# A change to a kernel

A Trainium2 kernel in Tile. Each change is traced through the code before it is run; then its result is given, and at the end why.

## The inputs

From the reference program:

~~~python
D_MODEL = 1024
BATCH = 1
SEQ = 1024
DEPTH = 1
N_MIXERS = 3
RMS_EPS = 1e-6
BLOCK = 128
NEG = -1e30
SWA_HEAD_DIM = 64
SWA_HEADS = D_MODEL // SWA_HEAD_DIM
SWA_KV_HEADS = SWA_HEADS // 8
SWA_GROUP = SWA_HEADS // SWA_KV_HEADS
WINDOW = 128
SB_HEAD_DIM = 64
SB_HEADS = D_MODEL // SB_HEAD_DIM
RET_QK_DIM = 256
RET_HEADS = D_MODEL // RET_QK_DIM
RET_V_DIM = 2 * RET_QK_DIM
D_FF = 4 * D_MODEL
N_A = len(range(0, DEPTH, N_MIXERS))
N_B = len(range(1, DEPTH, N_MIXERS))
N_C = len(range(2, DEPTH, N_MIXERS))
kernel_name = "hybrid_swa_stickbreak_retnet_trunk"
_drawn_inputs = setup_inputs
def setup_inputs(seed: int = 0) -> dict:
    key = jax.random.key(seed)
    ks = jax.random.split(key, 16)
    def dense(k, shape):
        return jax.random.normal(k, shape, jnp.float32) * (shape[-2] ** -0.5)
    def gain(k, shape):
        return 1.0 + 0.02 * jax.random.normal(k, shape, jnp.float32)
    swa_qkv_dim = (SWA_HEADS + 2 * SWA_KV_HEADS) * SWA_HEAD_DIM
    ret_in_dim = 2 * RET_HEADS * RET_QK_DIM + 2 * RET_HEADS * RET_V_DIM
    return {
        "x": jax.random.normal(ks[0], (BATCH, SEQ, D_MODEL), jnp.float32),
        "attn_norm": gain(ks[1], (DEPTH, D_MODEL)),
        "mlp_norm": gain(ks[2], (DEPTH, D_MODEL)),
        "final_norm": gain(ks[3], (D_MODEL,)),
        "swa_w_qkv": dense(ks[4], (N_A, D_MODEL, swa_qkv_dim)),
        "swa_sinks": 0.5 * jax.random.normal(ks[5], (N_A, SWA_HEADS), jnp.float32),
        "swa_w_o": dense(ks[6], (N_A, SWA_HEADS * SWA_HEAD_DIM, D_MODEL)),
        "sb_w_qkv": dense(ks[7], (N_B, D_MODEL, 3 * SB_HEADS * SB_HEAD_DIM)),
        "sb_w_o": dense(ks[8], (N_B, SB_HEADS * SB_HEAD_DIM, D_MODEL)),
        "ret_w_in": dense(ks[9], (N_C, D_MODEL, ret_in_dim)),
        "ret_w_o": dense(ks[10], (N_C, RET_HEADS * RET_V_DIM, D_MODEL)),
        "mlp_w_up": dense(ks[11], (DEPTH, D_MODEL, D_FF)),
        "mlp_w_down": dense(ks[12], (DEPTH, D_FF, D_MODEL)),
    }
def setup_inputs(seed=0):
    import zlib
    import numpy as np
    out = dict(_drawn_inputs(seed))
    spreads = {}
    factors = {'attn_norm': 5.903, 'mlp_norm': 8.462, 'final_norm': 26.979, 'swa_sinks': 82.082}
    for name, (base, spread) in spreads.items():
        noise = np.random.default_rng([zlib.crc32(name.encode()), seed]).standard_normal(out[name].shape)
        drawn = base * np.exp(spread * noise) if base else spread * noise
        out[name] = __import__('jax').numpy.asarray(drawn.astype(out[name].dtype))
    for name, factor in factors.items():
        out[name] = (out[name] * factor).astype(out[name].dtype)
    return out
~~~

## The kernel

This version passes the check below. Parts that the changes do not touch are left out, as marked.

~~~python
import numpy as np
import concourse.bass as bass
import concourse.tile as tile
from concourse import mybir
F32 = mybir.dt.float32
F32R = mybir.dt.float32r
I32 = mybir.dt.int32
AF = mybir.ActivationFunctionType
ALU = mybir.AluOpType
AX = mybir.AxisListType
PSUM = bass.MemoryType.PSUM
P = 128
T = 1024
DM = 1024
KT = DM // P
H = 16
HD = 64
NB = T // P
DFF = 4096
NG = DFF // (2 * P)
EPS = 1e-6
WARM = 9
Q0 = 4
RATE = 5.05
SCALE = HD ** -0.5
class Ordered:
    def __init__(self, tc, engine):
        self.tc, self.engine, self.ordered, self.prev = tc, engine, False, None
    def __getattr__(self, name):
        method = getattr(self.engine, name)
        def emit(*args, **kw):
            ins = method(*args, **kw)
            if self.ordered and self.prev is not None:
                self.tc.add_manual_dep(
                    ins.ins, self.prev,
                    mybir.DependencyInfo(mybir.DependencyClass.NoSync, mybir.DependencyReason.DATA), reason="order")
            self.prev = ins.ins.name if self.ordered else None
            return ins
        return emit
class Item:
    def __init__(self, first, second):
        self.steps = [first, second] if first else [second]
    def run(self):
        while self.steps:
            self.steps.pop(0)()
def trunk(tc, xT, gains, wqkv, wo, wup, wdn, bias_d, sinks_d, ident_d, mask_d, outT):
    nc = tc.nc
    v, s, g, pe = (Ordered(tc, e) for e in (nc.vector, nc.scalar, nc.gpsimd, nc.tensor))
    const = tc.alloc_tile_pool(name="const", bufs=1)
    big = tc.alloc_tile_pool(name="big", bufs=1)
    pmm = tc.alloc_tile_pool(name="pmm", bufs=2, space=PSUM)
    def atile(dt, name):
        return big.tile([P, 1024], dt, tag="A", name=name, bufs=16)
    def qtile(dt, name):
        return big.tile([P, 1024], dt, tag="Q", name=name, bufs=8)
    def otile(dt, name):
        return big.tile([P, 1024], dt, tag="O", name=name, bufs=6)
    def wtile(dt, name):
        return big.tile([P, 1024], dt, tag="W", name=name, bufs=6)
    def rtile(name):
        return big.tile([P, 1024], F32, tag="R", name=name, bufs=3)
    def mmtile(name):
        return pmm.tile([P, 512], F32, tag="mm", name=name)
    ident = const.tile([P, P], F32, name="ident")
    ones = const.tile([P, P], F32, name="ones")
    mask = const.tile([P, P], I32, name="mask")
    gn = const.tile([P, 3, KT], F32, name="gn")
    sinks = const.tile([P, KT, 4], F32, name="sinks")
    rq = const.tile([P, NB], F32, name="rq")
    eps = const.tile([P, 1], F32, name="eps")
    v.memset(ones, 1.0)
    v.memset(eps, EPS)
    tiny = []
    def mm(out, lhsT, rhs, start, stop, **kw):
        pe.matmul(out, lhsT=lhsT, rhs=rhs, start=start, stop=stop, **kw)
        if tiny:
            tiny.pop(0)()
    def tr(out, in_):
        pe.transpose(out, in_, ident)
    def wsplit(raw, hi, lo, sl):
        s.copy(hi[:, sl], raw[:, sl])
        v.tensor_tensor(lo[:, sl], raw[:, sl], hi[:, sl].bitcast(F32), op=ALU.subtract)
    def wload(src, alloc, name):
        raw = rtile(f"{name}_r")
        nc.sync.dma_start(raw, src)
        hi = alloc(F32R, f"{name}_h")
        lo = alloc(F32R, f"{name}_l")
        wsplit(raw, hi, lo, slice(0, 1024))
        return hi, lo
    def mm3(ps, w, x, sl, first, last):
        wh, wl = w
        xh, xl = x
        mm(ps, wh, xh[:, sl], first, False)
        mm(ps, wh, xl[:, sl], False, False)
        mm(ps, wl, xh[:, sl], False, last)
    def wsl(w, i):
        return w[0][:, i * P:(i + 1) * P], w[1][:, i * P:(i + 1) * P]
    def colsum(ps, sq, n, first, last):
        for b in range(n):
            mm(ps[:, b:b + 1], sq[:, b * P:(b + 1) * P], ones[:, 0:1], first and b == 0, last and b == n - 1,
               skip_group_check=True)
    def rstd(ps, n, name):
        st = const.tile([P, 4, NB], F32, tag="st", name=f"{name}_st", bufs=3)
        var, y0, b_, y = (st[:, i, 0:n] for i in range(4))
        s.activation(y, ps[:, 0:n], AF.Sqrt, bias=eps, scale=1.0 / DM)
        v.tensor_scalar(var, ps[:, 0:n], 1.0 / DM, EPS, op0=ALU.mult, op1=ALU.add)
        v.reciprocal(y0, y)
        v.tensor_tensor(b_, y0, y0, op=ALU.mult)
        v.scalar_tensor_tensor(b_, b_, -0.5, var, op0=ALU.mult, op1=ALU.mult)
        v.scalar_tensor_tensor(y, b_, 1.5, y0, op0=ALU.add, op1=ALU.mult)
        return y
    def diag(rn, b0, n, dg):
        v.tensor_tensor(dg[:, 0:n * P].rearrange("p (b c) -> p b c", b=n), ident.unsqueeze(1).to_broadcast([P, n, P]),
                        rn[:, b0:b0 + n].unsqueeze(2).to_broadcast([P, n, P]), op=ALU.mult)
    def bcast(n, ps, dg):
        mm(ps[:, 0:n * P], ones, dg[:, 0:n * P], True, True)
    att = tc.alloc_tile_pool(name="att", bufs=1)
    patt = tc.alloc_tile_pool(name="patt", bufs=1, space=PSUM)
    pe.ordered = True
    s.activation(rq, ones[:, 0:NB], AF.Square)
    warm = patt.tile([P, 512], F32, tag="pt", name="warm")
    for i in range(WARM):
        mm(warm[:, 0:P], ones, ones, True, True)
    def small(tag, name):
        return patt.tile([P, 512], F32, tag=tag, name=name)
    xg = []
    psk = patt.tile([P, 4, 256], F32, tag="S", name="psk", bufs=2)
    psv = patt.tile([P, 4, 256], F32, tag="S", name="psv", bufs=2)
    psk = psk.rearrange("p a b -> p (a b)")
    psv = psv.rearrange("p a b -> p (a b)")
    ssq, rbc = otile(F32, "ssq"), otile(F32, "rbc")
    HALVES = (slice(0, 512), slice(512, 1024))
    wkv = [(rtile(f"{n}_r"), wtile(F32R, f"{n}_h"), wtile(F32R, f"{n}_l")) for n in ("wk", "wv")]
    def kvpart(i, sl):
        raw, hi, lo = wkv[i]
        nc.sync.dma_start(raw[:, sl], wqkv[8 + i][:, sl])
        wsplit(raw, hi, lo, sl)
    xr = [qtile(F32, f"xr{k}") for k in range(KT)]
    sqs = {0: ssq}
    def squares(k):
        if k:
            sqs[k] = big.tile([P, 1024], F32, tag="PP", name=f"sq{k}", bufs=4)
        s.activation(sqs[k], xr[k], AF.Square)
        if 0 < k < 5:
            g.tensor_tensor(ssq, ssq, sqs[k], op=ALU.add)
        if k > 5:
            v.tensor_tensor(sqs[5], sqs[5], sqs[k], op=ALU.add)
        if k == KT - 1:
            v.tensor_tensor(ssq, ssq, sqs[5], op=ALU.add)
    n1_ps = small("pt", "n1_ps")
    rn = None
    for k in range(KT):
        xh = atile(F32R, f"xh{k}")
        xl = atile(F32R, f"xl{k}")
        for sl in HALVES if k == 0 else (slice(0, 1024),):
            nc.sync.dma_start(xr[k][:, sl], xT[:, k, sl])
            if k == 0 and sl.start == 0:
                nc.sync.dma_start(gn, gains)
                kvpart(0, slice(0, 256))
            s.activation(xh[:, sl], xr[k][:, sl], AF.Copy, scale=gn[:, 0, k:k + 1])
            v.scalar_tensor_tensor(xl[:, sl], xr[k][:, sl], gn[:, 0, k:k + 1], xh[:, sl].bitcast(F32),
                                   op0=ALU.mult, op1=ALU.subtract)
        for ka, sl in ((1, slice(256, 512)), (2, slice(512, 1024))):
            if k == ka:
# ... lines 165 to 168 left out
        if k == 3:
            nc.sync.dma_start(ident, ident_d)
            nc.sync.dma_start(mask, mask_d)
            nc.sync.dma_start(sinks, sinks_d)
        if k > 1:
            squares(k - 2)
        xg.append((xh, xl))
        if k == KT - 1:
            squares(k - 1)
            squares(k)
        for ps, w in ((psk, wkv[0]), (psv, wkv[1])):
            for sl in HALVES:
                mm3(ps[:, sl], wsl(w[1:], k), xg[k], sl, k == 0, k == KT - 1)
            if k == KT - 1 and rn is None:
                colsum(n1_ps, ssq, NB, True, True)
                rn = rstd(n1_ps, NB, "n1")
    qst, o_t, live, wts = {}, {}, {}, {}
    VV, KH, KL, h = [], [], [], []
    evq, prq, later = [], [], []
    mask_b = mask.unsqueeze(1).to_broadcast([P, 4, P])
    jobs = [("q", m) for m in range(KT)] + [("o", mp) for mp in range(4)]
    def item(queue, first, second):
        it = Item(first, second)
        queue.append(it)
        return it
    def misc(n, any_=True):
        while later:
            it = later.pop(0)
            if it.steps:
                it.steps.pop(0)()
        while n and (evq or (any_ and prq)):
            it = (evq or prq).pop(0)
            if it.steps:
                it.steps.pop(0)()
                later.append(it)
                n -= 1
    def flush(items):
        for it in items:
            it.run()
    def prepare(j):
        if j >= len(jobs) or j in wts:
            return
        kind, m = jobs[j]
        raw = rtile(f"w{j}_r")
        nc.sync.dma_start(raw, wqkv[m] if kind == "q" else wo[0, m])
        hi, lo = wtile(F32R, f"w{j}_h"), wtile(F32R, f"w{j}_l")
        wts[j] = (hi, lo, [item(
            prq, lambda sl=sl: s.copy(hi[:, sl], raw[:, sl]),
            lambda sl=sl: v.tensor_tensor(lo[:, sl], raw[:, sl], hi[:, sl].bitcast(F32), op=ALU.subtract))
            for sl in HALVES])
# ... lines 219 to 252 left out
                    def hi_part(ps=ps, sl=sl, a=a, b=b):
                        s.copy(a[0:64, sl], ps[0:64])
                        s.copy(b[64:128, sl], ps[64:128])
                    def lo_part(ps=ps, sl=sl, a=a, b=b):
                        v.tensor_tensor(a[64:128, sl], ps[0:64], a[0:64, sl].bitcast(F32), op=ALU.subtract)
                        v.tensor_tensor(b[0:64, sl], ps[64:128], b[64:128, sl].bitcast(F32), op=ALU.subtract)
# ... lines 259 to 266 left out
    def fill(n):
        for _ in range(n):
            if next(filler, 0) == 0:
                return False
        return True
    def u_sinks(u):
        pr, b = divmod(u, 4)
        if b == 0:
            bias = att.tile([P, 2, P], F32, tag="bias", name=f"bias{pr}", bufs=2)
            nc.sync.dma_start(bias, bias_d[pr])
            live["bias", pr] = bias
        t = att.tile([P, 4, P + 1], F32, tag="t", name=f"t{u}", bufs=4)
        sm = att.tile([P, 3, 4], F32, tag="sm", name=f"sm{u}", bufs=4)
        live["t", u], live["sm", u] = t, sm
        g.tensor_copy(t[:, :, P:P + 1], sinks[:, pr].unsqueeze(2))
        if b == 0:
            g.memset(t[:, 0:2, 0:P], -1e30)
    def u_scores(u):
        pr, b = divmod(u, 4)
        kg = pr // 4
        S = patt.tile([P, 4, 256], F32, tag="S", name=f"S{u}", bufs=2)
# ... lines 288 to 298 left out
    def u_take(u):
        b = u % 4
        S, tm = live["S", u], live["t", u][:, :, 0:P]
        if b:
            s.copy(tm, S[:, :, 0:P])
            v.copy_predicated(tm, mask_b, S[:, :, P:2 * P])
        else:
            s.copy(tm[:, 2:4], S[:, 2:4, 0:P])
            v.copy_predicated(tm[:, 0:2], mask_b[:, 0:2], S[:, 0:2, 0:P])
            v.copy_predicated(tm[:, 2:4], mask_b[:, 2:4], S[:, 2:4, P:2 * P])
    def u_bias(u):
        pr, b = divmod(u, 4)
        tm = live["t", u][:, :, 0:P]
        for bl in range(2):
            n = 2 * b + bl
            v.scalar_tensor_tensor(tm[:, 2 * bl:2 * bl + 2], tm[:, 2 * bl:2 * bl + 2], rq[:, n:n + 1],
                                   live["bias", pr], op0=ALU.mult, op1=ALU.add)
    def u_max(u):
        v.tensor_reduce(live["sm", u][:, 0], live["t", u], axis=AX.X, op=ALU.max, negate=True)
    def u_exp(u, slots):
        t, sm = live["t", u], live["sm", u]
        for i in slots:
            s.activation(t[:, i], t[:, i], AF.Exp, bias=sm[:, 0, i:i + 1], accum_out=sm[:, 1, i:i + 1])
    def u_norm(u):
        tm, sm = live["t", u][:, :, 0:P], live["sm", u]
        v.reciprocal(sm[:, 2], sm[:, 1])
        g.tensor_tensor(tm, tm, sm[:, 2].unsqueeze(2).to_broadcast([P, 4, P]), op=ALU.mult)
    def u_transpose(u):
        t = live["t", u]
        pt = patt.tile([P, 512], F32, tag="pt", name=f"pt{u}")
        for i in range(4):
            tr(pt[:, i * P:(i + 1) * P], t[:, i, 0:P])
        live["pt", u] = pt
    def u_split(u):
        pt = live["pt", u]
        hl = att.tile([P, 2, 512], F32R, tag="hl", name=f"hl{u}", bufs=2)
        live["hl", u] = hl
        s.copy(hl[:, 0], pt)
        v.tensor_tensor(hl[:, 1], pt, hl[:, 0].bitcast(F32), op=ALU.subtract)
    def u_masks(u):
        hl = live["hl", u]
        cp = []
        for nm_, co, op_ in (("cur", 1, ALU.is_ge), ("prv", -1, ALU.is_gt)):
            m_ = big.tile([P, 1024], F32R, tag="PP", name=f"{nm_}{u}", bufs=4).rearrange("p (a c) -> p a c", a=2)
            g.affine_select(out=m_.rearrange("p a (h q) -> p (a h) q", h=4),
                            in_=hl.bitcast(F32).rearrange("p a (h q) -> p (a h) q", h=4),
                            pattern=[[0, 8], [co, P]], compare_op=op_, fill=0.0,
                            base=0, channel_multiplier=-co)
            cp.append(m_)
        live["cp", u] = cp
    def u_values(u):
# ... lines 350 to 352 left out
        pv = patt.tile([P, 2, 2, P], F32, tag="pv", name=f"pv{u}")
# ... lines 354 to 363 left out
    def u_low(u):
        pv = live["pv", u]
        c = att.tile([P, 256], F32, tag="c", name=f"c{u}", bufs=2).rearrange("p (a q) -> p a q", a=2)
        live["c", u] = c
        s.copy(c[0:64], pv[64:128, :, 0])
        s.copy(c[64:128], pv[0:64, :, 1])
    def u_sum(u):
        pv, c = live["pv", u], live["c", u]
        for hd in range(2):
            rows = slice(hd * 64, hd * 64 + 64)
            v.tensor_tensor(c[rows], pv[rows, :, hd], c[rows], op=ALU.add)
    def u_high(u):
        pr, b = divmod(u, 4)
        if b == 0:
            alloc = otile if pr < 3 else ktile if pr == 3 else wtile if pr == 4 else atile
            o_t[pr] = (alloc(F32R, f"oh{pr}"), alloc(F32R, f"ol{pr}"))
        s.copy(o_t[pr][0][:, b * 256:b * 256 + 256], live["c", u].rearrange("p a q -> p (a q)"))
    def u_rest(u):
        pr, b = divmod(u, 4)
        hi, lo = (x[:, b * 256:b * 256 + 256] for x in o_t[pr])
        v.tensor_tensor(lo, live["c", u].rearrange("p a q -> p (a q)"), hi.bitcast(F32), op=ALU.subtract)
    def ktile(dt, name):
        return big.tile([P, 1024], dt, tag="K", name=name, bufs=4)
# ... lines 387 to 390 left out
    for hf in range(2):
        diag(rn, hf * 4, 4, dg1[hf])
    v.tensor_scalar(rq, rn, SCALE, None, op0=ALU.mult)
# ... lines 394 to 396 left out
    for hf in range(2):
        ps = small(("pv", "pt")[hf], f"n1_{hf}")
# ... lines 399 to 401 left out
    def kprep(kg, queue):
        kh = big.tile([P, 1024], F32R, tag="K", name=f"kh{kg}", bufs=4)
        kl = big.tile([P, 1024], F32R, tag="K", name=f"kl{kg}", bufs=4)
        src = slice(kg * 64, kg * 64 + 64)
        oth = slice(64 - kg * 64, 128 - kg * 64)
        def one(sl):
            s.copy(kh[src, sl], kf[src, sl])
            s.copy(kh[oth, sl], kh[src, sl].bitcast(F32))
        def two(sl):
            v.tensor_tensor(kl[src, sl], kf[src, sl], kh[src, sl].bitcast(F32), op=ALU.subtract)
            v.tensor_copy(kl[oth, sl], kl[src, sl].bitcast(F32))
# ... lines 413 to 415 left out
    def vprep(n):
        ps = small(("pt", "pv")[n % 2], f"vt{n}")
        tr(ps[:, 0:P], vT[:, n * P:(n + 1) * P])
        vv = att.tile([P, 2, 2, 64], F32R, name=f"vv{n}")
        pv_ = ps[:, 0:P].rearrange("p (g d) -> p g d", g=2)
        s.activation(vv[:, :, 0], pv_, AF.Copy, scale=rn[:, n:n + 1])
        v.scalar_tensor_tensor(vv[:, :, 1], pv_, rn[:, n:n + 1], vv[:, :, 0].bitcast(F32),
                               op0=ALU.mult, op1=ALU.subtract)
        VV.append(vv)
# ... lines 425 to 430 left out
    NU = 4 * KT
# ... lines 432 to 443 left out
        on = lambda u: 0 <= u < NU
# ... lines 445 to 488 left out
    mlp = tc.alloc_tile_pool(name="mlp", bufs=1)
    dram = tc.alloc_tile_pool(name="dram", bufs=1, space=bass.MemoryType.DRAM)
    pml = tc.alloc_tile_pool(name="pml", bufs=1, space=PSUM)
    BANKS = {"X": 3, "Z": 1, "Y": 2}
    def bank(tag, name):
        if tag == "mm":
            return mmtile(name)
        return pml.tile([P, 512], F32, tag=tag, name=name, bufs=BANKS[tag])
    def pptile(dt, name):
        return big.tile([P, 1024], dt, tag="PP", name=name, bufs=4)
    def two(tile_):
        return tile_.rearrange("p (a c) -> p a c", a=2)
    def temp(name):
        return mlp.tile([P, 2, 512], F32, tag="t4", name=name, bufs=6)
    def sqtile(name):
        return mlp.tile([P, 512], F32, tag="sq", name=name, bufs=4)
    def split1(src, alloc, name):
        t = two(alloc(F32R, name))
        s.copy(t[:, 0], src)
        v.tensor_tensor(t[:, 1], src, t[:, 0].bitcast(F32), op=ALU.subtract)
        return t[:, 0], t[:, 1]
    def split2(src, alloc, name):
        hi, lo = two(alloc(F32R, f"{name}_h")), two(alloc(F32R, f"{name}_l"))
        s.copy(hi, src)
        v.tensor_tensor(lo, src, hi.bitcast(F32), op=ALU.subtract)
        return [(hi[:, i], lo[:, i]) for i in range(2)]
    def mm3b(ps, w, x, c, first, last):
        (wh, wl), (xh, xl) = w, x
        c = slice(c * P, c * P + P)
        mm(ps, wh[:, c], xh, first, False, skip_group_check=True)
        mm(ps, wh[:, c], xl, False, False, skip_group_check=True)
        mm(ps, wl[:, c], xh, False, last, skip_group_check=True)
    hd = [dram.tile([P, T], F32, name=f"hd{m}") for m in range(KT)]
    hid = [[dram.tile([P, 2, 512], F32, name=f"hid{i}_{gg}") for gg in range(NG // 2)] for i in range(7)]
    stat = {}
    def stat_part(hf, i, n=3):
        if i == 0:
            stat["ps", hf] = bank("Y", f"n2s{hf}")
        ps, sq = stat["ps", hf], stat["sq", hf][i]
        for b in range(4):
            tiny.append(lambda b=b: pe.matmul(
                ps[:, b:b + 1], lhsT=sq[:, b * P:(b + 1) * P], rhs=ones[:, 0:1], start=i == 0 and b == 0,
                stop=i == n - 1 and b == 3, skip_group_check=True))
    def stat_sum(hf):
        while tiny:
            tiny.pop(0)()
        rn2 = rstd(stat["ps", hf], 4, f"n2_{hf}")
        dg = sqtile(f"dg2_{hf}")
        diag(rn2, 0, 4, dg)
        stat["dg", hf] = dg
    def stat_bcast(hf):
        ps = bank("Y", f"n2b{hf}")
        bcast(4, ps, stat.pop(("dg", hf)))
        return ps
    def square(m, hf):
        sl = HALVES[hf]
        sq = sqtile(f"sq2_{m}_{hf}")
        s.activation(sq, h[m][:, sl], AF.Square)
        parts = stat.setdefault(("sq", hf), [])
        if m in (0, 6, 7):
            parts.append(sq)
        else:
            g.tensor_tensor(parts[0], parts[0], sq, op=ALU.add)
    x1, x2, XP = [], [], {}
    def scaled(out, i, hf, rb):
        for e in range(2):
            m = 2 * i + e
            ins = v.scalar_tensor_tensor(out[:, e], h[m][:, HALVES[hf]], gn[:, 1, m:m + 1], rb,
                                         op0=ALU.mult, op1=ALU.mult)
        return ins
    def his(src, alloc, name):
        hi, lo = two(alloc(F32R, f"{name}_h")), two(alloc(F32R, f"{name}_l"))
        s.copy(hi, src)
        def los():
            v.tensor_tensor(lo, src, hi.bitcast(F32), op=ALU.subtract)
            return [(hi[:, i], lo[:, i]) for i in range(2)]
        return los
    def first_half(i, rb):
        xt = temp(f"x1_{i}")
        scaled(xt, i, 0, rb)
        x1.append(xt)
        return his(xt, qtile, f"xb{i}")
    def stored(i, hf):
        for m in (2 * i, 2 * i + 1):
            nc.sync.dma_start(hd[m][:, HALVES[hf]], h[m][:, HALVES[hf]])
    def second_half(i, rb):
        for m in (2 * i, 2 * i + 1):
            hm = h[m][:, HALVES[1]]
            v.scalar_tensor_tensor(hm, hm, gn[:, 1, m:m + 1], rb, op0=ALU.mult, op1=ALU.mult)
    def t_sums(i):
        ta = (temp if i < 2 else lambda n: two(atile(F32, n)))(f"ta{i}")
        v.tensor_tensor(ta[:, 1], h[2 * i][:, HALVES[1]], x1[i][:, 0], op=ALU.subtract)
        v.tensor_tensor(ta[:, 0], h[2 * i + 1][:, HALVES[1]], ta[:, 1], op=ALU.subtract)
        return ta
    def t3_sum(i):
        v.tensor_tensor(x1[i][:, 0], TA[i][:, 0], x1[i][:, 0], op=ALU.subtract)
    def t4_sum(i):
        v.tensor_tensor(x1[i][:, 1], x1[i][:, 1], TA[i][:, 0], op=ALU.subtract)
    def b22_split(i):
        XP["b22", i] = split1(h[2 * i + 1][:, HALVES[1]], atile if i else ktile, f"xc{i}")
    def ring(tags):
        n = [0]
        def alloc(dt, name):
            n[0] += 1
            return tags[(n[0] - 1) % len(tags)](dt, name)
        return alloc
    def ring_up():
        W, O = [wtile], [otile]
        return ring(W * 2 + O * 2 + [ktile, atile] + W * 4 + O * 2)
    WU = {}
    def up_first(p, alloc):
        raw = two(rtile(f"wu{p}a"))
        nc.sync.dma_start(raw, wup[p, 0])
        WU["a11", p], WU["a12", p] = split2(raw, alloc, f"wa{p}")
        return raw
    SUM = {}
    def up_sums(p, raw, alloc):
        if raw is None:
            raw = two(rtile(f"wu{p}c"))
            nc.sync.dma_start(raw, wup[p, 0])
        rw = two(rtile(f"wu{p}b"))
        nc.sync.dma_start(rw, wup[p, 1])
        sa, sb = alloc(f"sa{p}"), alloc(f"sb{p}")
        g.tensor_tensor(sb[:, 0], raw[:, 0], rw[:, 0], op=ALU.subtract)
        g.tensor_tensor(sa[:, 0], rw[:, 1], sb[:, 0], op=ALU.subtract)
        g.tensor_tensor(sa[:, 1], rw[:, 0], rw[:, 1], op=ALU.add)
        g.tensor_tensor(sb[:, 1], raw[:, 1], sa[:, 0], op=ALU.subtract)
        SUM[p] = rw, sa, sb
    def up_splits(p):
        rw, sa, sb = SUM.pop(p)
        WU["s2", p], WU["s1", p] = split2(sa, walloc, f"ws{p}")
        WU["a22", p] = split1(rw[:, 1], walloc, f"wb{p}")
        WU["s3", p], WU["s4", p] = split2(sb, walloc, f"wt{p}")
    def up_load(p):
        raw, rw = two(rtile(f"wu{p}c")), two(rtile(f"wu{p}b"))
        nc.sync.dma_start(raw, wup[p, 0])
        nc.sync.dma_start(rw, wup[p, 1])
        return raw, rw
    def up_sums_inplace(p, raw, rw):
        s2 = sqtile(f"s2_{p}")
        g.tensor_tensor(raw[:, 0], raw[:, 0], rw[:, 0], op=ALU.subtract)
        g.tensor_tensor(s2, rw[:, 1], raw[:, 0], op=ALU.subtract)
        g.tensor_tensor(rw[:, 0], rw[:, 0], rw[:, 1], op=ALU.add)
        g.tensor_tensor(raw[:, 1], raw[:, 1], s2, op=ALU.subtract)
        return s2
    PS, OUT = {}, {}
    TERM = {1: ("a11", "b11"), 2: ("a12", "b21"), 3: ("s4", "b22"), 4: ("a22", "t4"),
            5: ("s1", "t1"), 6: ("s2", "t2"), 7: ("s3", "t3")}
    def relu2(out, a):
        v.scalar_tensor_tensor(out, a, 0.0, a, op0=ALU.max, op1=ALU.mult)
    def up_mms(n, p, hooks={}):
        wn, xn = TERM[n]
        key = {1: "X", 6: "X", 7: "X", 4: "X", 2: "Z", 5: "Y", 3: "Y"}[n]
        first, last = n in (1, 2, 5), n in (4, 2, 3)
        if first:
            PS[key, p] = bank("mm" if n == 1 and p == 3 else key, f"u{key}{p}")
        for i in range(4):
            mm3b(PS[key, p], WU[wn, p], XP[xn, i], i, first and i == 0, last and i == 3)
            if i in hooks:
                hooks[i]()
    def store(n, p, ap):
        nc.sync.dma_start(hid[n - 1][p // 2][:, p % 2], ap)
    def c11_add(p):
        c11 = OUT["a", p][:, 0]
        v.tensor_tensor(c11, PS["Z", p], c11, op=ALU.add)
    def snapshot(n, p):
        if n == 1:
            OUT["a", p] = two(pptile(F32, f"oa{p}"))
        else:
            OUT["b", p] = temp(f"ob{p}")
        s.copy(OUT["a" if n == 1 else "b", p][:, 0], PS["X", p])
    def c11_relu(p):
        c11 = OUT["a", p][:, 0]
        s.activation(c11, c11, AF.Relu)
        s.activation(c11, c11, AF.Square)
        store(2, p, c11)
    def up_evac(n, p):
        ps = PS["Y" if n == 3 else "X", p]
# ... lines 667 to 686 left out
        elif n == 4:
# ... lines 688 to 691 left out
            store(4, p, d4)
            g.tensor_tensor(c21, c21, c22, op=ALU.add)
            store(7, p, c21)
        elif n == 3:
            c12, d6 = OUT["b", p][:, 0], OUT["b", p][:, 1]
            v.tensor_tensor(c12, ps, c12, op=ALU.add)
            relu2(c12, c12)
            v.tensor_tensor(d6, c11, c12, op=ALU.add)
            store(6, p, d6)
            g.tensor_tensor(c12, c12, c22, op=ALU.subtract)
            store(3, p, c12)
    def up_product(n, p):
        up_mms(n, p)
        if n != 5:
            up_evac(n, p)
    def ealloc(dt, name):
        return otile(dt, name)
    woa = [wtile] * 4 + [pptile] * 4
    def wo_load(mp):
        return wload(wo[1, mp], lambda dt, n: woa.pop(0)(dt, n), f"wo1_{mp}")
    ws = [wo_load(mp) for mp in range(4)]
    for p in range(3):
        up_first(p, ealloc)
    for p in range(2):
        up_sums(p, None, lambda name: two(ktile(F32, name)))
    obanks = ["mm", "X", "mm", "X", "X"]
    TA, LO = {}, {}
    def oblock(m, hf):
        ps = bank(obanks[(hf * KT + m) % 5], f"o1_{m}_{hf}")
        for kk in range(4):
            mm3(ps, wsl(ws[m // 2], (m % 2) * 4 + kk), o_t[4 + kk], HALVES[hf], kk == 0, kk == 3)
        return ps
    def oadd(m, hf, ps):
        v.tensor_tensor(h[m][:, HALVES[hf]], ps, h[m][:, HALVES[hf]], op=ALU.add)
        square(m, hf)
    for m in range(KT):
        oadd(m, 0, oblock(m, 0))
    for e in (v, s, g):
        e.ordered = True
    rb = None
    for m in range(KT):
        if m == 0:
            for i in range(3):
                stat_part(0, i)
        if m == 7:
            stat_part(1, 0)
        ps = oblock(m, 1)
        if m == 1:
            rb = stat_bcast(0)
        if 2 <= m < 5:
            LO[m - 1] = first_half(m - 1, rb)
        if 2 <= m < 6:
            XP["b11", m - 2], XP["b21", m - 2] = LO[m - 2]()
        if m == 6:
            WU["s2", 0], WU["s1", 0] = LO["ws0"]()
        oadd(m, 1, ps)
        if m == 0:
            stat_sum(0)
            for i in range(4):
                stored(i, 0)
            wu3 = two(rtile("wu3a"))
            nc.sync.dma_start(wu3, wup[3, 0])
        if m == 1:
            LO[0] = first_half(0, rb)
        if m in (3, 4):
            WU["a22", m - 3] = split1(SUM[m - 3][0][:, 1], wtile, f"wb{m - 3}")
        if m == 4:
            u2 = up_load(2)
        if m == 5:
            LO["ws0"] = his(SUM[0][1], wtile, "ws0")
        if m % 2 == 1:
            stored(m // 2, 1)
    s2_2 = up_sums_inplace(2, *u2)
    stat_part(1, 1)
    stat_part(1, 2)
    LO["wt0"] = his(SUM[0][2], wtile, "wt0")
    WU["s3", 0], WU["s4", 0] = LO["wt0"]()
    up_mms(1, 0)
    stat_sum(1)
    LO["wa3"] = his(wu3, ktile, "wa3")
    snapshot(1, 0)
    WU["a11", 3], WU["a12", 3] = LO["wa3"]()
    bc = []
    up_mms(2, 0, {2: lambda: bc.append(stat_bcast(1))})
    rb = bc[0]
    second_half(0, rb)
    LO["ws1"] = None
    for p in range(4):
        if p < 3:
            c11_add(p)
        TA[p] = t_sums(p)
        LO[p] = his(TA[p], atile, f"xt{p}")
        if p == 3:
            t3_sum(0)
            XP["t2", p], XP["t1", p] = LO[p]()
            t4_sum(0)
            break
        up_mms(1, p + 1)
        snapshot(1, p + 1)
        if p == 1:
            LO["ws1"] = his(SUM[1][1], otile, "ws1")
        second_half(p + 1, rb)
        XP["t2", p], XP["t1", p] = LO[p]()
        up_mms(2, p + 1)
    def t34(i, alloc):
        LO["xu", i] = his(x1[i], alloc, f"xu{i}")
    def t34_lo(i):
        XP["t3", i], XP["t4", i] = LO["xu", i]()
    t34(0, atile)
    up_mms(6, 0)
    WU["s2", 1], WU["s1", 1] = LO["ws1"]()
    t3_sum(1)
    t4_sum(1)
    snapshot(6, 0)
    t34(1, ktile)
    t34_lo(0)
    up_mms(5, 0)
    t3_sum(2)
    t4_sum(2)
    walloc = ring_up()
    s2h, s1h = walloc(F32R, "ws2_h"), walloc(F32R, "ws2_l")
    s2h, s1h = two(s2h), two(s1h)
    s.copy(s2h[:, 0], s2_2)
    s.copy(s1h[:, 0], u2[1][:, 0])
    t34_lo(1)
    up_mms(6, 1)
    snapshot(6, 1)
    t3_sum(3)
    t4_sum(3)
    t34(2, atile)
    t34(3, otile)
    v.tensor_tensor(s2h[:, 1], s2_2, s2h[:, 0].bitcast(F32), op=ALU.subtract)
    v.tensor_tensor(s1h[:, 1], u2[1][:, 0], s1h[:, 0].bitcast(F32), op=ALU.subtract)
    WU["s2", 2], WU["s1", 2] = (s2h[:, 0], s2h[:, 1]), (s1h[:, 0], s1h[:, 1])
    t34_lo(2)
    up_mms(5, 1)
    t34_lo(3)
    c11_relu(0)
    up_product(6, 2)
    LO["wt1"] = his(SUM[1][2], otile, "wt1")
    WU["a22", 2] = split1(u2[1][:, 1], walloc, "wb2")
    WU["s3", 1], WU["s4", 1] = LO["wt1"]()
    c11_add(3)
    u3 = up_load(3)
    for i in range(3):
        b22_split(i)
    def c22_sum(p):
        c22 = OUT["a", p][:, 1]
        OUT["d", p] = temp(f"od{p}")
        s.copy(c22, PS["X", p])
        v.tensor_tensor(c22, PS["Y", p], c22, op=ALU.add)
        relu2(c22, c22)
        store(5, p, c22)
    def d1_sum(p):
        c11, c22 = OUT["a", p][:, 0], OUT["a", p][:, 1]
        v.tensor_tensor(OUT["d", p][:, 0], c11, c22, op=ALU.add)
        store(1, p, OUT["d", p][:, 0])
    up_mms(7, 0)
    c22_sum(0)
    b22_split(3)
    c11_relu(1)
    LO["wt2"] = his(u2[0], walloc, "wt2")
    d1_sum(0)
    up_mms(7, 1)
    c22_sum(1)
    WU["s3", 2], WU["s4", 2] = LO["wt2"]()
    s2_3 = up_sums_inplace(3, *u3)
    d1_sum(1)
    up_product(4, 0)
    up_product(3, 0)
    c11_relu(2)
    up_product(4, 1)
    up_mms(5, 2)
    up_product(3, 1)
    c11_relu(3)
    WU["s2", 3] = split1(s2_3, walloc, "ws3a")
    WU["s1", 3] = split1(u3[1][:, 0], walloc, "ws3b")
    WU["a22", 3] = split1(u3[1][:, 1], walloc, "wb3")
    up_product(7, 2)
    WU["s3", 3], WU["s4", 3] = split2(u3[0], walloc, "wt3")
    up_product(6, 3)
    up_product(4, 2)
    EARLY = 4
    raw4 = up_first(EARLY, walloc)
    up_mms(5, 3)
    up_product(3, 2)
    up_sums(EARLY, raw4, temp)
    up_product(7, 3)
    for e in (v, s, g):
# ... lines 881 to 884 left out
    for p in range(EARLY, NG):
        nxt = p + 1
        order += [(6, p), (5, p), (7, p)]
        order += ([(1, nxt)] if nxt < NG else []) + [(4, p)] + ([(2, nxt)] if nxt < NG else []) + [(3, p)]
    for n, p in order:
        if n == 6 and p + 1 < NG:
# ... lines 891 to 894 left out
    DOWN = {1: (A11, A22, ALU.add), 4: (A22, None, None), 5: (A11, A12, ALU.add), 7: (A12, A22, ALU.subtract),
            2: (A21, A22, ALU.add), 3: (A11, None, None), 6: (A21, A11, ALU.subtract)}
    INTO = {1: ((0, 0, 1), (1, 1, 1)), 4: ((0, 0, 1), (1, 0, 1)), 5: ((0, 0, -1), (0, 1, 1)), 7: ((0, 0, 1),),
            2: ((1, 0, 1), (1, 1, -1)), 3: ((0, 1, 1), (1, 1, 1)), 6: ((1, 1, 1),)}
    SEQ = (4, 1, 5, 7, 2, 3, 6)
    def operands(n, gg, alloc):
        a, b, op = DOWN[n]
        xr_ = two((qtile if n == SEQ[0] else ktile)(F32, f"hr{n}_{gg}"))
        nc.sync.dma_start(xr_, hid[n - 1][gg])
        wr = two(rtile(f"wd{n}_{gg}"))
        nc.sync.dma_start(wr, wdn[a, gg])
        if op is not None:
            w2 = two(pptile(F32, f"we{n}_{gg}"))
            nc.sync.dma_start(w2, wdn[b, gg])
            wr_, wr = wr, temp(f"wf{n}_{gg}")
            v.tensor_tensor(wr, wr_, w2, op=op)
        return split2(wr, alloc, f"dw{n}_{gg}"), split2(xr_, alloc, f"dx{n}_{gg}")
    fin = {}
    def sumsq(key, parts, cols, eng):
        for m in parts:
            if key not in fin:
                fin[key] = sqtile(f"ssq3{key}")[:, 0:cols.stop - cols.start]
                s.activation(fin[key], h[m][:, cols], AF.Square)
            else:
                sq = sqtile(f"sq3_{key}_{m}")[:, 0:cols.stop - cols.start]
                s.activation(sq, h[m][:, cols], AF.Square)
                eng.tensor_tensor(fin[key], fin[key], sq, op=ALU.add)
    def finish(t0, t1, sums, tags):
        sl, n = slice(t0, t1), t1 - t0
        nb = n // P
        ps_s = bank(tags[0], f"n3_{t0}")
        for i, sq in enumerate(sums):
            colsum(ps_s, sq, nb, i == 0, i == len(sums) - 1)
        rn3 = rstd(ps_s, nb, f"n3_{t0}")
        dg = sqtile(f"dg{t0}")
        diag(rn3, 0, nb, dg)
        yield
        ps = bank(tags[1], f"n3b_{t0}")
        bcast(nb, ps, dg)
        for mp in range(4):
            yield
            out = temp(f"out{t0}_{mp}")
            for e in range(2):
                m = 2 * mp + e
                v.scalar_tensor_tensor(out[:, e, 0:n], h[m][:, sl], gn[:, 2, m:m + 1], ps[:, 0:n],
                                       op0=ALU.mult, op1=ALU.mult)
            nc.sync.dma_start(outT[:, 2 * mp:2 * mp + 2, sl], out[:, :, 0:n])
    def evac(n, ps4, c0, c1):
        for mp, ps in enumerate(ps4):
            for mb, hf, sign in INTO[n]:
                m = 2 * mp + mb
                dst = h[m][:, hf * 512 + c0:hf * 512 + c1]
                if sign > 0:
                    v.tensor_tensor(dst, ps, dst, op=ALU.add)
                else:
                    v.tensor_tensor(dst, dst, ps, op=ALU.subtract)
    def step(ps4, w, x, g_, order_):
        for mp in order_:
            mm3b(ps4[mp], w, x, mp, g_ == 0, g_ == NG - 1)
    for k, n in enumerate(SEQ[:-1]):
        tags = ("X", "X", "X", "Z") if k % 2 == 0 else ("Y", "Y", "mm", "mm")
        ps4 = [bank(t, f"d{n}_{mp}") for mp, t in enumerate(tags)]
        for gg in range(NG // 2):
            wv_, xv_ = operands(n, gg, walloc)
            for e in range(2):
                step(ps4, wv_[e], xv_[e], 2 * gg + e, range(4))
            if k == 5:
                sumsq("a", (gg,), HALVES[0], g)
        if k == 0:
            h = []
            for m in range(KT):
                hm = atile(F32, f"hr{m}")
                nc.sync.dma_start(hm, hd[m])
                h.append(hm)
        evac(n, ps4, 0, 512)
    n = SEQ[-1]
    keep = []
    last_tags = [qtile] * 8 + [atile] * 8 + [wtile] * 6 + [otile] * 6 + [pptile, pptile, ktile, ktile]
    banks = [bank("X", f"d{n}_{i}") for i in range(3)] + [bank("Z", f"d{n}_3")]
    ps_q = [[banks[2 * q + mp // 2][:, (mp % 2) * 256:(mp % 2) * 256 + 256] for mp in range(4)] for q in range(2)]
    def lalloc(dt, name):
        return last_tags.pop(0)(dt, name)
    def mmq(q, g_, mp, first):
        (wh, wl), (xh, xl) = keep[g_]
        c, tq = slice(mp * P, mp * P + P), slice(q * 256, q * 256 + 256)
        ps = ps_q[q][mp]
        mm(ps, wh[:, c], xh[:, tq], first, False, skip_group_check=True)
        mm(ps, wh[:, c], xl[:, tq], False, False, skip_group_check=True)
        mm(ps, wl[:, c], xh[:, tq], False, g_ == NG - 1, skip_group_check=True)
    fa = None
    for gg in range(NG // 2):
        wv_, xv_ = operands(n, gg, lalloc)
        for e in range(2):
            keep.append((wv_[e], xv_[e]))
            for mp in range(4):
                mmq(0, 2 * gg + e, mp, 2 * gg + e == 0 and mp % 2 == 0)
        if gg < 4:
            sumsq("b", (2 * gg,), HALVES[1], g)
        if gg == 4:
            fa = finish(0, 512, [fin["a"]], ("Y", "Y"))
        if gg >= 4 and gg % 2 == 0:
            next(fa)
    evac(n, ps_q[0], 0, 256)
    sumsq("c", (1, 3, 5, 7), slice(512, 768), v)
    fb = finish(512, 768, [fin["b"][:, 0:256], fin["c"]], ("mm", "mm"))
    for mp in range(4):
        for g_ in range(NG):
            mmq(1, g_, mp, g_ == 0 and mp % 2 == 0)
            if g_ in (5, 11):
                next(fa, None)
            if mp > 0 and g_ in (3, 13):
                next(fb, None)
        dst = h[2 * mp + 1][:, 768:1024]
        v.tensor_tensor(dst, ps_q[1][mp], dst, op=ALU.add)
        if mp < 3:
            sumsq("d", (2 * mp + 1,), slice(768, 1024), v)
        else:
            sq = sqtile("sq3_last")[:, 0:256]
            s.activation(sq, dst, AF.Square)
    for f in (fa, fb, finish(768, 1024, [fin["b"][:, 256:512], fin["d"], sq], ("Y", "Y"))):
        for _ in f:
            pass
    pml.release()
# ... lines 1018 to 1022 left out
def kernel(**inputs):
# ... lines 1024 to 1027 left out
    arrays = {
        "xT": x.T.reshape(KT, P, T).transpose(1, 0, 2),
        "gains": np.stack([a["attn_norm"][0], a["mlp_norm"][0], a["final_norm"]]).reshape(3, KT, P).transpose(2, 0, 1),
        "wqkv": a["swa_w_qkv"][0].reshape(KT, P, 10, P).transpose(2, 1, 0, 3).reshape(10, P, 1024),
        "wo": a["swa_w_o"][0].reshape(2, 4, P, 4, 2, P).transpose(0, 3, 2, 4, 1, 5).reshape(2, 4, P, 1024),
        "wup": a["mlp_w_up"][0].reshape(4, 2, P, NG, 2, P).transpose(3, 4, 2, 1, 0, 5).reshape(NG, 2, P, 2, 512),
        "wdn": a["mlp_w_down"][0].reshape(NG // 2, 2, 2, P, 4, 2, P).transpose(5, 2, 0, 3, 1, 4, 6).reshape(
            4, NG // 2, P, 2, 512),
        "sinks": np.broadcast_to(a["swa_sinks"][0].reshape(1, KT, 1, 2), (P, KT, 2, 2)).reshape(P, KT, 4),
    }
    idx = np.arange(P)
# ... lines 1039 to 1047 left out
    d = {n: nc.dram_tensor(n, x.shape, mybir.dt.from_np(x.dtype), kind="ExternalInput").ap() for n, x in arrays.items()}
    out = nc.dram_tensor("outT", (P, KT, T), F32, kind="ExternalOutput").ap()
# ... lines 1050 to 1055 left out
~~~

## The check

Each version is built for the chip and then run in the instruction-level simulator with its race detector on. The run must end, and the outputs must be finite and agree with the reference within bounds. A version can fail by a data race, a semaphore race, a deadlock, NaN or inf, wrong values, a read of memory that it has not written, or a refusal by the build. The simulator fills memory that was never written with NaN and refuses most reads of bytes that still belong to an earlier tile. Tile gives a tile its slot at its first write; tiles of one tag take their slots in the order in which the code first writes them, while other ready work may be reordered; a deadlock over slots is found when the kernel is built.

## Change 1, to the kernel above

~~~diff
--- before.py
+++ after.py
@@ -19,7 +19,7 @@
 DFF = 4096
 NG = DFF // (2 * P)
 EPS = 1e-6
-WARM = 9
+WARM = 11
 Q0 = 4
 RATE = 5.05
 SCALE = HD ** -0.5
@@ -118,7 +118,7 @@
     patt = tc.alloc_tile_pool(name="patt", bufs=1, space=PSUM)
     pe.ordered = True
     s.activation(rq, ones[:, 0:NB], AF.Square)
-    warm = patt.tile([P, 512], F32, tag="pt", name="warm")
+    warm = patt.tile([P, 512], F32, tag="pv", name="warm")
     for i in range(WARM):
         mm(warm[:, 0:P], ones, ones, True, True)
     def small(tag, name):
@@ -141,12 +141,8 @@
         if k:
             sqs[k] = big.tile([P, 1024], F32, tag="PP", name=f"sq{k}", bufs=4)
         s.activation(sqs[k], xr[k], AF.Square)
-        if 0 < k < 5:
-            g.tensor_tensor(ssq, ssq, sqs[k], op=ALU.add)
-        if k > 5:
-            v.tensor_tensor(sqs[5], sqs[5], sqs[k], op=ALU.add)
-        if k == KT - 1:
-            v.tensor_tensor(ssq, ssq, sqs[5], op=ALU.add)
+        if k:
+            v.tensor_tensor(ssq, ssq, sqs[k], op=ALU.add)
     n1_ps = small("pt", "n1_ps")
     rn = None
     for k in range(KT):
@@ -179,9 +175,17 @@
         for ps, w in ((psk, wkv[0]), (psv, wkv[1])):
             for sl in HALVES:
                 mm3(ps[:, sl], wsl(w[1:], k), xg[k], sl, k == 0, k == KT - 1)
-            if k == KT - 1 and rn is None:
-                colsum(n1_ps, ssq, NB, True, True)
-                rn = rstd(n1_ps, NB, "n1")
+                if k == 0 and ps is psk and sl.start == 0:
+                    for i in range(2):
+                        mm(warm[:, 0:P], ones, ones, True, True)
+            if k == KT - 1 and ps is psk:
+                for b in range(NB):
+                    tiny.append(lambda b=b: pe.matmul(
+                        n1_ps[:, b:b + 1], lhsT=ssq[:, b * P:(b + 1) * P], rhs=ones[:, 0:1], start=b == 0,
+                        stop=b == NB - 1, skip_group_check=True))
+    while tiny:
+        tiny.pop(0)()
+    rn = rstd(n1_ps, NB, "n1")
     qst, o_t, live, wts = {}, {}, {}, {}
     VV, KH, KL, h = [], [], [], []
     evq, prq, later = [], [], []
@@ -521,14 +525,15 @@
     hd = [dram.tile([P, T], F32, name=f"hd{m}") for m in range(KT)]
     hid = [[dram.tile([P, 2, 512], F32, name=f"hid{i}_{gg}") for gg in range(NG // 2)] for i in range(7)]
     stat = {}
-    def stat_part(hf, i, n=3):
-        if i == 0:
+    def stat_part(hf, i):
+        first, last = (i == 1, i == 0) if hf == 0 else (i == 0, i == 2)
+        if first:
             stat["ps", hf] = bank("Y", f"n2s{hf}")
         ps, sq = stat["ps", hf], stat["sq", hf][i]
         for b in range(4):
             tiny.append(lambda b=b: pe.matmul(
-                ps[:, b:b + 1], lhsT=sq[:, b * P:(b + 1) * P], rhs=ones[:, 0:1], start=i == 0 and b == 0,
-                stop=i == n - 1 and b == 3, skip_group_check=True))
+                ps[:, b:b + 1], lhsT=sq[:, b * P:(b + 1) * P], rhs=ones[:, 0:1], start=first and b == 0,
+                stop=last and b == 3, skip_group_check=True))
     def stat_sum(hf):
         while tiny:
             tiny.pop(0)()
@@ -548,7 +553,7 @@
         if m in (0, 6, 7):
             parts.append(sq)
         else:
-            g.tensor_tensor(parts[0], parts[0], sq, op=ALU.add)
+            (v if hf == 0 and m == 5 else g).tensor_tensor(parts[0], parts[0], sq, op=ALU.add)
     x1, x2, XP = [], [], {}
     def scaled(out, i, hf, rb):
         for e in range(2):
@@ -562,6 +567,13 @@
         def los():
             v.tensor_tensor(lo, src, hi.bitcast(F32), op=ALU.subtract)
             return [(hi[:, i], lo[:, i]) for i in range(2)]
+        return los
+    def his1(src, alloc, name):
+        x = two(alloc(F32R, name))
+        s.copy(x[:, 0], src)
+        def los():
+            v.tensor_tensor(x[:, 1], src, x[:, 0].bitcast(F32), op=ALU.subtract)
+            return x[:, 0], x[:, 1]
         return los
     def first_half(i, rb):
         xt = temp(f"x1_{i}")
@@ -584,8 +596,10 @@
         v.tensor_tensor(x1[i][:, 0], TA[i][:, 0], x1[i][:, 0], op=ALU.subtract)
     def t4_sum(i):
         v.tensor_tensor(x1[i][:, 1], x1[i][:, 1], TA[i][:, 0], op=ALU.subtract)
-    def b22_split(i):
-        XP["b22", i] = split1(h[2 * i + 1][:, HALVES[1]], atile if i else ktile, f"xc{i}")
+    def b22_his(i):
+        LO["xc", i] = his1(h[2 * i + 1][:, HALVES[1]], atile if i > 1 else ktile, f"xc{i}")
+    def b22_lo(i):
+        XP["b22", i] = LO["xc", i]()
     def ring(tags):
         n = [0]
         def alloc(dt, name):
@@ -594,7 +608,7 @@
         return alloc
     def ring_up():
         W, O = [wtile], [otile]
-        return ring(W * 2 + O * 2 + [ktile, atile] + W * 4 + O * 2)
+        return ring(W * 2 + O * 2 + [atile, atile] + W * 2 + O * 2 + W * 2)
     WU = {}
     def up_first(p, alloc):
         raw = two(rtile(f"wu{p}a"))
@@ -716,9 +730,11 @@
         up_sums(p, None, lambda name: two(ktile(F32, name)))
     obanks = ["mm", "X", "mm", "X", "X"]
     TA, LO = {}, {}
-    def oblock(m, hf):
+    def oblock(m, hf, late=None):
         ps = bank(obanks[(hf * KT + m) % 5], f"o1_{m}_{hf}")
         for kk in range(4):
+            if late and kk == 2:
+                late()
             mm3(ps, wsl(ws[m // 2], (m % 2) * 4 + kk), o_t[4 + kk], HALVES[hf], kk == 0, kk == 3)
         return ps
     def oadd(m, hf, ps):
@@ -731,30 +747,29 @@
     rb = None
     for m in range(KT):
         if m == 0:
-            for i in range(3):
+            for i in (1, 2, 0):
                 stat_part(0, i)
-        if m == 7:
-            stat_part(1, 0)
-        ps = oblock(m, 1)
+        ps = oblock(m, 1, (lambda: stat_part(1, 0)) if m == 7 else None)
+        if m == 0:
+            stat_sum(0)
         if m == 1:
             rb = stat_bcast(0)
         if 2 <= m < 5:
             LO[m - 1] = first_half(m - 1, rb)
         if 2 <= m < 6:
             XP["b11", m - 2], XP["b21", m - 2] = LO[m - 2]()
-        if m == 6:
-            WU["s2", 0], WU["s1", 0] = LO["ws0"]()
+        if m in (3, 4):
+            WU["a22", m - 3] = LO["wb", m - 3]()
         oadd(m, 1, ps)
         if m == 0:
-            stat_sum(0)
             for i in range(4):
                 stored(i, 0)
             wu3 = two(rtile("wu3a"))
             nc.sync.dma_start(wu3, wup[3, 0])
         if m == 1:
             LO[0] = first_half(0, rb)
-        if m in (3, 4):
-            WU["a22", m - 3] = split1(SUM[m - 3][0][:, 1], wtile, f"wb{m - 3}")
+        if m in (1, 2):
+            LO["wb", m - 1] = his1(SUM[m - 1][0][:, 1], wtile, f"wb{m - 1}")
         if m == 4:
             u2 = up_load(2)
         if m == 5:
@@ -764,11 +779,10 @@
     s2_2 = up_sums_inplace(2, *u2)
     stat_part(1, 1)
     stat_part(1, 2)
-    LO["wt0"] = his(SUM[0][2], wtile, "wt0")
-    WU["s3", 0], WU["s4", 0] = LO["wt0"]()
+    LO["wa3"] = his(wu3, wtile, "wa3")
+    WU["s2", 0], WU["s1", 0] = LO["ws0"]()
     up_mms(1, 0)
     stat_sum(1)
-    LO["wa3"] = his(wu3, ktile, "wa3")
     snapshot(1, 0)
     WU["a11", 3], WU["a12", 3] = LO["wa3"]()
     bc = []
@@ -788,10 +802,14 @@
             break
         up_mms(1, p + 1)
         snapshot(1, p + 1)
-        if p == 1:
+        if p == 0:
+            LO["wt0"] = his(SUM[0][2], otile, "wt0")
+        if p == 2:
             LO["ws1"] = his(SUM[1][1], otile, "ws1")
         second_half(p + 1, rb)
         XP["t2", p], XP["t1", p] = LO[p]()
+        if p == 0:
+            WU["s3", 0], WU["s4", 0] = LO["wt0"]()
         up_mms(2, p + 1)
     def t34(i, alloc):
         LO["xu", i] = his(x1[i], alloc, f"xu{i}")
@@ -827,14 +845,19 @@
     up_mms(5, 1)
     t34_lo(3)
     c11_relu(0)
+    LO["wt1"] = his(SUM[1][2], otile, "wt1")
+    LO["wb", 2] = his1(u2[1][:, 1], walloc, "wb2")
+    b22_his(0)
+    WU["s3", 1], WU["s4", 1] = LO["wt1"]()
+    WU["a22", 2] = LO["wb", 2]()
     up_product(6, 2)
-    LO["wt1"] = his(SUM[1][2], otile, "wt1")
-    WU["a22", 2] = split1(u2[1][:, 1], walloc, "wb2")
-    WU["s3", 1], WU["s4", 1] = LO["wt1"]()
+    b22_his(1)
+    b22_lo(0)
     c11_add(3)
     u3 = up_load(3)
-    for i in range(3):
-        b22_split(i)
+    b22_lo(1)
+    b22_his(2)
+    b22_his(3)
     def c22_sum(p):
         c22 = OUT["a", p][:, 1]
         OUT["d", p] = temp(f"od{p}")
@@ -848,7 +871,8 @@
         store(1, p, OUT["d", p][:, 0])
     up_mms(7, 0)
     c22_sum(0)
-    b22_split(3)
+    b22_lo(2)
+    b22_lo(3)
     c11_relu(1)
     LO["wt2"] = his(u2[0], walloc, "wt2")
     d1_sum(0)
@@ -856,9 +880,9 @@
     c22_sum(1)
     WU["s3", 2], WU["s4", 2] = LO["wt2"]()
     s2_3 = up_sums_inplace(3, *u3)
-    d1_sum(1)
     up_product(4, 0)
     up_product(3, 0)
+    d1_sum(1)
     c11_relu(2)
     up_product(4, 1)
     up_mms(5, 2)
@@ -931,6 +955,16 @@
         yield
         ps = bank(tags[1], f"n3b_{t0}")
         bcast(nb, ps, dg)
+        if t1 == T:
+            rb = ps[:, 0:n].unsqueeze(1)
+            for i in range(2):
+                k, hg = 4 - i, hgs[i]
+                v.tensor_tensor(hg[:, 0:k], hg[:, 0:k], rb.to_broadcast([P, k, n]), op=ALU.mult)
+                if i:
+                    v.scalar_tensor_tensor(hg[:, k], h[7][:, sl], gn[:, 2, 7:8], ps[:, 0:n],
+                                           op0=ALU.mult, op1=ALU.mult)
+                nc.sync.dma_start(outT[:, 4 * i:4 * i + 4, sl], hg)
+            return
         for mp in range(4):
             yield
             out = temp(f"out{t0}_{mp}")
@@ -971,7 +1005,7 @@
     keep = []
     last_tags = [qtile] * 8 + [atile] * 8 + [wtile] * 6 + [otile] * 6 + [pptile, pptile, ktile, ktile]
     banks = [bank("X", f"d{n}_{i}") for i in range(3)] + [bank("Z", f"d{n}_3")]
-    ps_q = [[banks[2 * q + mp // 2][:, (mp % 2) * 256:(mp % 2) * 256 + 256] for mp in range(4)] for q in range(2)]
+    ps_q = [[banks[2 * q + mp % 2][:, (mp // 2) * 256:(mp // 2) * 256 + 256] for mp in range(4)] for q in range(2)]
     def lalloc(dt, name):
         return last_tags.pop(0)(dt, name)
     def mmq(q, g_, mp, first):
@@ -982,12 +1016,13 @@
         mm(ps, wh[:, c], xl[:, tq], False, False, skip_group_check=True)
         mm(ps, wl[:, c], xh[:, tq], False, g_ == NG - 1, skip_group_check=True)
     fa = None
+    hgs = []
     for gg in range(NG // 2):
         wv_, xv_ = operands(n, gg, lalloc)
         for e in range(2):
             keep.append((wv_[e], xv_[e]))
             for mp in range(4):
-                mmq(0, 2 * gg + e, mp, 2 * gg + e == 0 and mp % 2 == 0)
+                mmq(0, 2 * gg + e, mp, 2 * gg + e == 0 and mp < 2)
         if gg < 4:
             sumsq("b", (2 * gg,), HALVES[1], g)
         if gg == 4:
@@ -999,7 +1034,7 @@
     fb = finish(512, 768, [fin["b"][:, 0:256], fin["c"]], ("mm", "mm"))
     for mp in range(4):
         for g_ in range(NG):
-            mmq(1, g_, mp, g_ == 0 and mp % 2 == 0)
+            mmq(1, g_, mp, g_ == 0 and mp < 2)
             if g_ in (5, 11):
                 next(fa, None)
             if mp > 0 and g_ in (3, 13):
@@ -1008,6 +1043,10 @@
         v.tensor_tensor(dst, ps_q[1][mp], dst, op=ALU.add)
         if mp < 3:
             sumsq("d", (2 * mp + 1,), slice(768, 1024), v)
+            if mp % 2 == 0:
+                hgs.append(temp(f"hg{mp}").rearrange("p a c -> p (a c)").rearrange("p (a c) -> p a c", a=4))
+            for m in (2 * mp, 2 * mp + 1) if mp < 2 else (4, 5, 6):
+                s.activation(hgs[m // 4][:, m % 4], h[m][:, 768:1024], AF.Copy, scale=gn[:, 2, m:m + 1])
         else:
             sq = sqtile("sq3_last")[:, 0:256]
             s.activation(sq, dst, AF.Square)
~~~

### Trace

1. Hunks in order.
 - `WARM` 9→11, and `warm` moves to PSUM tag "pv".
 - Every `sqs[k]` is added into `ssq` on `v`.
 - Two more warm matmuls run at k=0. The n1 column sums go through `tiny`, and `rstd` follows the loop.
 - `stat_part` gets a new order for hf 0, and the m=5 add of hf 0 goes to `v`.
 - `his1` is new. `b22_split` becomes `b22_his`/`b22_lo`, with xc1 in tag K.
 - The ring becomes W2, O2, A2, W2, O2, W2.
 - `oblock` gets `late`, `stat_sum(0)` moves earlier, and wb0/wb1 are copied earlier.
 - wa3 goes K→W and wt0 goes W→O. ws1 is written at p=2. wt1, wb2 and xc0 come before product (6,2).
 - `d1_sum(1)` moves later.
 - `finish` gets a special tail with `hgs`. The last product's bank layout changes.

2. Warm and PSUM. Banks are mm 2, pt 1, pv 1, and S 2×2 (4×256×4 B = 4 KiB per tile), eight in all. `warm` and `n1_ps` now use different tags. The extra warm matmuls write the pv bank while psk accumulates in S banks, so no `start` clears psk's bits; by the Trainium skill's PSUM page, `first_mm` clears only its own bank. `small("pv", ...)` is written later than warm's last write. Closed.

3. Is `ssq` complete when summed? k=2..7 call squares(0..5), and k=7 adds squares 6 and 7. `sqs[1..7]` in PP (4 slots) each die at one `v` add. At k=7, after psk, 8 closures are queued. psv's 2×3 `mm` calls pop 6, and `while tiny` pops 2 before `rstd`. b=0 carries start; columns 1..7 then overwrite clear bits. `ps is psk` compares the same rearranged object. Closed.

4. `stat_part` for hf 0 runs in order 1, 2, 0: start at i=1 and stop at i=0, and the bank is allocated at i=1. `oblock(0,1)` has 12 `mm` calls for 12 closures, so `stat_sum(0)` finds all of them issued. For hf 1, `late` at kk=2 queues 4 closures with 6 `mm` calls left. Parts 1 and 2 are queued after the loop and drained in `up_mms(1, 0)`. Each call has its own `first` and `last`. The sq tag holds three parts plus dg2_0, and sq2_0_1 waits only for matmuls issued earlier. Closed.

5. Tag W (6 slots). At the second half of the o-projection: wo1_0 (2), wo1_1 (2), oh4, ol4.
 - wo1_0 dies after `oblock(1,1)`, giving wb0 (m=1) and wb1 (m=2).
 - wo1_1 dies after m=3, giving ws0_h (m=5) and wa3_h.
 - oh4/ol4 die after `oblock(7,1)`, giving ws0_l and wa3_l.
 That makes six, each waiting on earlier PE work. After (5,0) and (2,3), ws2_h and ws2_l fit: wb0, wb1, ws2 ×2, two free. Closed.

6. Tag K (4 slots): sa0, sb0, sa1, sb1. sa0 dies at ws0_l and sb0 at wt0_l, so xu1_h and xu1_l get their slots. sa1 dies at ws1_l, which serves xc0. sb1 dies at wt1_l, which serves xc1. K is then full, and the new ring takes none. Closed.

7. Tag O: `otile` has `bufs=6`. Does the move of wt0 into it fit?
 - `up_first(p, ealloc)` for p=0..2: wa0, wa1, wa2, two tiles each, 6 in use.
 - (2,0) ends wa0. `LO["wt0"] = his(SUM[0][2], otile, "wt0")` at p=0 takes 2: wt0 2, wa1 2, wa2 2.
 - (2,1) ends wa1. `LO["ws1"] = his(SUM[1][1], otile, "ws1")` at p=2 uses these: wt0 2, ws1 2. (2,2) ends wa2, leaving 2 free.
 - `t34(3, otile)` takes xu3_h and xu3_l: 6 in use. xu3 holds operands t3/t4 of block 3, which products (7,p) and (4,p) read for every p.
 - (5,1) ends ws1, so 2 are free. `LO["wt1"] = his(SUM[1][2], otile, "wt1")` copies wt1_h into one.
 - Next comes `LO["wb", 2] = his1(u2[1][:, 1], walloc, "wb2")`. Ring positions 0 and 1 went to ws2_h/ws2_l; position 2 is `otile`.

8. Which slots remain for wb2 and wt1_l? The claims are wt0 2, xu3 2, wt1 2 and wb2 1, seven tiles on six slots. Since a slot is given at first write, wt1_h (on `s`), then wb2's first half (on `s`), then wt1_l (on `v`) are the emitted first writes. wb2's copy can take the sixth slot, because wt1_l is not yet written. Step 7's implied failure at wb2 is therefore corrected: the tile left over is wt1_l, unless allocation order reserves it first, in which case wb2 is left over. Either way one write waits for a release.

9. What can release an O slot?
 - wt0: `WU["s3", 0], WU["s4", 0]` are slices of both its tiles, and TERM 3 reads s4, so the last reader is `up_product(3, 0)`.
 - wt1: read by (7,1) and (3,1). wb2: read by (4,2). xu3: read to the end.
 The earliest release is therefore (3,0).

10. Can (3,0) run while wt1_l waits? Before it on the ordered PE stand (6,2), (7,0), (7,1) and (4,0). (7,1) reads `WU["s3", 1]`, whose low part is wt1_l itself. So wt1_l waits for (3,0), which waits behind (7,1), which waits for wt1_l. In the other case wb2's copy on `s` waits, and `b22_his(0)` follows it on `s`, which is ordered since `e.ordered = True`. (3,0) reads `XP["b22", 0]`, so that is also a cycle. Neither schedule escapes.

11. Was the old count within six? Formerly wt0 sat in W. O held xu3 2, wt1 2, wb2 and wt2_h, exactly six. The new placement adds wt0's two while ring positions 2 and 3 remain O, so the count agrees with the passing code and the excess is new. The omitted `up_evac` lines could only add claims on O, not release wt0 before its (3,0) read.

12. The remaining places. R (3 slots): wu3a, wu2c, wu2b; u3 takes the slots of wu3a and wu2b, whose readers are emitted earlier. In the last product, mp 0 and 1 carry start, one per bank of each q, and mp 2 and 3 write the other 256 columns with clear bits. `hgs` gets columns 0..3 and 0..2 from `s`, and column 3 of the second is written by `v` before its DMA. `d1_sum(1)` still follows `c22_sum(1)`. No fault there.

13. Weighing: one finding, certain on both orders of slot grant. Tag O needs seven tiles before product (3,0), and the release it needs lies behind the waiting write. The build should meet this cycle over slots before any value is computed. The forecast is a deadlock.

Verdict before the run: it deadlocks (chance of passing: 4 in 100).

### Result

The version deadlocked.

~~~text
DeadlockException: Deadlock detected!
Tile wu3b_3660 (needed by I-3662, InstDMACopy from kernel.py::639) is waiting for a slot of tag 'R' of pool 'big' (bufs=3); all of that tag's slots are held by wu2b_3292, wu2c_3291, wu3c_3659.
Tile wt1_l_3633 (needed by I-3639, InstTensorTensor from kernel.py::32) is waiting for a slot of tag 'O' of pool 'big' (bufs=6); all of that tag's slots are held by wb2_3635, wt0_h_3438, wt0_l_3439, wt1_h_3632, xu3_h_3609, xu3_l_3610.
Tile xc1_3655 (needed by I-3656, InstTensorCopy from kernel.py::32) is waiting for a slot of tag 'K' of pool 'big' (bufs=4); all of that tag's slots are held by sb1_2998, xc0_3637, xu1_h_3566, xu1_l_3567.
If the tiles on a line above must be live at the same time, raise bufs= for their tag or give some of them another tag.
  line 1089, in kernel: with tile.TileContext(nc) as tc:
~~~

## Trying a fix

Steps 8 to 10 found it: `wt1_l_3633` lacks an O slot, held by wt0, `wt1_h_3632`, `wb2_3635` and xu3; the R and K lines follow from it. A repair must take wt1 off O; step 5's two free W slots fit.

~~~diff
--- before.py
+++ after.py
@@ -846,5 +846,5 @@
     t34_lo(3)
     c11_relu(0)
-    LO["wt1"] = his(SUM[1][2], otile, "wt1")
+    LO["wt1"] = his(SUM[1][2], wtile, "wt1")
     LO["wb", 2] = his1(u2[1][:, 1], walloc, "wb2")
     b22_his(0)
~~~

O then holds wt0 two, xu3 two, wb2 and wt2_h: six; wt3 follows (3,0), which frees wt0. W holds wb0, wb1, ws2 two and wt1 two: also six. The next W writes, ws3b and wb3, follow (4,0) and (4,1), which free wb0 and wb1. With wt1_l written, sb1 and later wu2b are released. The risk is the reordered ring beyond the left-out lines, which the deadlock may have hidden; a pass is likely. Chance of passing: 86 in 100.

The patched version passed the check.

The run confirms that the change passes with wt1 in W; the patched version was not run on a chip. The patch cures the fault at which the build stopped: it removes the excess claims on O and gives up no part of the change. The left-out ring allocations passed as part of the whole version, without a separate test. The try's "must" was too strong: the message itself names more `bufs` for the tag, or another tag for some of its tiles, and the tiles on O other than wt1 were not tried.

## Why change 1 failed

Tile grants a slot at first write and keeps it until the tile's last use, so a tag deadlocks when the release that a write waits for depends on that write; here the reader that would release a slot is queued behind a reader of the waiting tile. The rule comes from Tile's slot order, the code's `bufs` counts and the ordered queues. Before the change, wt0's place in W kept the claims on O within six while wt1 was there.

On a chip. The build stops while the instructions are being ordered, so no program exists and nothing reaches a chip.

The trace in hindsight. The deadlock forecast was right. Steps 7 to 10 decided it, and they hold: the count, the earliest release and the blocked queue. Step 8 left open which tile would be stranded, but its exception, a slot reserved in allocation order, is not how Tile works: a slot is given at first write, and wb2's comes before wt1_l's. The failing run shows wt1_l stranded, so step 10's other branch did not occur. Steps 6 and 12 counted tags K and R as sound, which rests on wt1's low half being written; the patched version's pass bears out that condition. Step 13's seven are the tiles up to the stalled write; in code order `wt2_h` is an eighth claim on O before (3,0). Step 11 touched the left-out part of `up_evac` but rested nothing on it.

To carry over. When a change moves a tile to another slot tag, count every tile of that tag live at its first write and at each later one, ring entries included. Where the count exceeds `bufs`, check whether the use that frees a slot depends on the waiting write, through data, another tag's slots or an ordered queue.
